# Rework of the trailing TensorE microbenchmark block in bench(): new width/offset sweeps, paired-segment orders, and row- and column-tiled fp32 matmuls

A Trainium2 kernel in Tile, reviewed for correctness before it was run.

## The reference

~~~python
import math
import jax, jax.numpy as jnp
from jax import lax
import numpy as np
D_MODEL = 1024
BATCH = 1
SEQ = 512
DEPTH = 2
CTX_LEN = 256
GRID_W = 64
N_EVEN = (DEPTH + 1) // 2
N_ODD = DEPTH // 2
EPS = 1e-6
D_FOURIER = D_MODEL // 2
N_FOURIER_GROUPS = 4
FOURIER_GROUP_DIM = D_FOURIER // N_FOURIER_GROUPS
D_HYENA = D_MODEL // 2
HYENA_EMB_DIM = 33
HYENA_BANDS = (HYENA_EMB_DIM - 1) // 2
HYENA_FILTER_WIDTH = 64
HYENA_TARGET = 1e-2
HYENA_FAST_DECAY_PCT = 0.3
HYENA_SLOW_DECAY_PCT = 1.5
HYENA_MIN_DECAY = math.log(HYENA_TARGET) / HYENA_FAST_DECAY_PCT
HYENA_MAX_DECAY = math.log(HYENA_TARGET) / HYENA_SLOW_DECAY_PCT
MLA_HEADS = 16
Q_LORA_RANK = 256
KV_LORA_RANK = 128
QK_NOPE_DIM = 64
QK_ROPE_DIM = 32
V_HEAD_DIM = 64
QK_HEAD_DIM = QK_NOPE_DIM + QK_ROPE_DIM
ROPE_THETA = 10000.0
Q_BLOCK = 128
D_FF = 2816
kernel_name = 'hybrid_fourier_hyena_mla_dit_block'
def _f32(a):
    return a.astype(jnp.float32)
def _rms_norm(x, g):
    x32 = _f32(x)
    y = x32 * lax.rsqrt(jnp.mean(x32 * x32, axis=-1, keepdims=True) + EPS)
    return (y * _f32(g)).astype(x.dtype)
def _dwconv3(x, w, b):
    xp = jnp.pad(x, ((0, 0), (1, 1), (0, 0)))
    return xp[:, :-2] * w[0] + xp[:, 1:-1] * w[1] + xp[:, 2:] * w[2] + b
def _adaln(cond, w_mod, b_mod):
    mod = jax.nn.silu(cond) @ w_mod + b_mod
    return jnp.split(mod[:, None, :], 6, axis=-1)
def _modulate(h, shift, scale):
    return h * (1 + scale) + shift
def _hyena_filter_spectrum(L, w1, b1, w2, b2, w3, b3, w4, freq):
    pos = jnp.arange(L, dtype=jnp.float32)
    t = pos / max(L - 1, 1)
    bands = jnp.linspace(1e-4, HYENA_BANDS - 1, HYENA_BANDS, dtype=jnp.float32)
    ang = (2.0 * math.pi / L) * pos[:, None] * bands[None, :]
    z = jnp.concatenate([t[:, None], jnp.cos(ang), -jnp.sin(ang)], axis=-1)
    f = _f32(freq)
    h = jnp.sin(f * (z @ _f32(w1) + _f32(b1)))
    h = jnp.sin(f * (h @ _f32(w2) + _f32(b2)))
    h = jnp.sin(f * (h @ _f32(w3) + _f32(b3)))
    h = h @ _f32(w4)
    deltas = jnp.linspace(HYENA_MIN_DECAY, HYENA_MAX_DECAY, D_HYENA, dtype=jnp.float32)
    decay = jnp.exp(-t[:, None] * jnp.abs(deltas)[None, :])
    h_fwd = h[:, :D_HYENA] * decay
    h_bwd = h[:, D_HYENA:] * decay
    two_sided = jnp.concatenate([h_fwd, jnp.zeros((1, D_HYENA), jnp.float32), h_bwd[:0:-1]], axis=0)
    two_sided = two_sided / jnp.sum(jnp.abs(two_sided), axis=0, keepdims=True)
    return jnp.fft.rfft(two_sided, axis=0)
def _long_conv(u, spectrum, bias):
    L = u.shape[1]
    u32 = _f32(u)
    y = jnp.fft.irfft(jnp.fft.rfft(u32, n=2 * L, axis=1) * spectrum[None], n=2 * L, axis=1)[:, :L]
    return (y + u32 * _f32(bias)).astype(u.dtype)
def _fourier_hyena_mixer(h, w_in, w_out, conv_w, conv_b, w1, b1, w2, b2, w3, b3, w4, freq, hy_bias):
    B, L, _ = h.shape
    proj = h @ w_in
    u_f = _f32(proj[..., :D_FOURIER]).reshape(B, L, N_FOURIER_GROUPS, FOURIER_GROUP_DIM)
    y_f = jnp.fft.fft2(u_f, axes=(1, 3), norm='ortho').real.reshape(B, L, D_FOURIER).astype(h.dtype)
    u_h = _dwconv3(proj[..., D_FOURIER:], conv_w, conv_b)
    x0, x1, v = jnp.split(u_h, 3, axis=-1)
    spectrum = _hyena_filter_spectrum(L, w1, b1, w2, b2, w3, b3, w4, freq)
    y_h = x0 * _long_conv(v * x1, spectrum, hy_bias)
    return jnp.concatenate([y_f, y_h], axis=-1) @ w_out
def _rope_2d(x, rope):
    cos_r, sin_r, cos_c, sin_c = rope
    q4 = QK_ROPE_DIM // 4
    half = QK_ROPE_DIM // 2
    def rot(xa, cos, sin):
        x1, x2 = xa[..., :q4], xa[..., q4:]
        cos = cos[None, :, None, :]
        sin = sin[None, :, None, :]
        return jnp.concatenate([x1 * cos - x2 * sin, x1 * sin + x2 * cos], axis=-1)
    out = jnp.concatenate([rot(x[..., :half], cos_r, sin_r), rot(x[..., half:], cos_c, sin_c)], axis=-1)
    return out.astype(x.dtype)
def _mla_queries(a_q, q_a_norm, w_uq, q_norm, rope):
    B, L, _ = a_q.shape
    q = (_rms_norm(a_q, q_a_norm) @ w_uq).reshape(B, L, MLA_HEADS, QK_HEAD_DIM)
    q = _rms_norm(q, q_norm)
    if rope is not None:
        q = jnp.concatenate([q[..., :QK_NOPE_DIM], _rope_2d(q[..., QK_NOPE_DIM:], rope)], axis=-1)
    return q
def _mla_keys_values(a_kv, kv_a_norm, w_ukv, k_norm, rope):
    B, L, _ = a_kv.shape
    ckv = _rms_norm(a_kv[..., :KV_LORA_RANK], kv_a_norm)
    k_pe = a_kv[..., KV_LORA_RANK:]
    kv = (ckv @ w_ukv).reshape(B, L, MLA_HEADS, QK_NOPE_DIM + V_HEAD_DIM)
    k_nope, v = kv[..., :QK_NOPE_DIM], kv[..., QK_NOPE_DIM:]
    k_pe = jnp.broadcast_to(k_pe[:, :, None, :], (B, L, MLA_HEADS, QK_ROPE_DIM))
    k = _rms_norm(jnp.concatenate([k_nope, k_pe], axis=-1), k_norm)
    if rope is not None:
        k = jnp.concatenate([k[..., :QK_NOPE_DIM], _rope_2d(k[..., QK_NOPE_DIM:], rope)], axis=-1)
    return k, v
def _attend_blocks(q, k, v):
    B, S, H, Dq = q.shape
    nb = S // Q_BLOCK
    qb = q.reshape(B, nb, Q_BLOCK, H, Dq).transpose(1, 0, 2, 3, 4)
    scale = QK_HEAD_DIM ** -0.5
    def one(qblk):
        s = jnp.einsum('bqhd,bkhd->bhqk', qblk, k, preferred_element_type=jnp.float32) * scale
        p = jax.nn.softmax(s, axis=-1).astype(v.dtype)
        return jnp.einsum('bhqk,bkhv->bqhv', p, v)
    o = lax.map(one, qb)
    return o.transpose(1, 0, 2, 3, 4).reshape(B, S, H * V_HEAD_DIM)
def _conv_ffn(h, w_up, conv_w, conv_b, w_down):
    gate, val = jnp.split(h @ w_up, 2, axis=-1)
    return (jax.nn.silu(_dwconv3(gate, conv_w, conv_b)) * val) @ w_down
def setup_inputs(seed: int = 0) -> dict:
    key = jax.random.key(seed)
    ks = iter(jax.random.split(key, 40))
    def nrm(shape, scale):
        return scale * jax.random.normal(next(ks), shape, jnp.float32)
    def gain(shape):
        return 1.0 + 0.02 * jax.random.normal(next(ks), shape, jnp.float32)
    D = D_MODEL
    return {
        'x': nrm((BATCH, SEQ, D), 1.0),
        'c': nrm((BATCH, D), 1.0),
        'ctx': nrm((BATCH, CTX_LEN, D), 1.0),
        'c_ctx': nrm((D,), 1.0),
        'norm1': gain((DEPTH, D)),
        'norm2': gain((DEPTH, D)),
        'w_mod': nrm((DEPTH, D, 6 * D), 0.5 * D ** -0.5),
        'b_mod': nrm((DEPTH, 6 * D), 0.01),
        'ffn_w_up': nrm((DEPTH, D, 2 * D_FF), D ** -0.5),
        'ffn_conv_w': nrm((DEPTH, 3, D_FF), 3 ** -0.5),
        'ffn_conv_b': nrm((DEPTH, D_FF), 0.01),
        'ffn_w_down': nrm((DEPTH, D_FF, D), D_FF ** -0.5),
        'fh_w_in': nrm((N_EVEN, D, D_FOURIER + 3 * D_HYENA), D ** -0.5),
        'fh_w_out': nrm((N_EVEN, D_FOURIER + D_HYENA, D), (D_FOURIER + D_HYENA) ** -0.5),
        'hy_conv_w': nrm((N_EVEN, 3, 3 * D_HYENA), 3 ** -0.5),
        'hy_conv_b': nrm((N_EVEN, 3 * D_HYENA), 0.01),
        'hy_filt_w1': nrm((N_EVEN, HYENA_EMB_DIM, HYENA_FILTER_WIDTH), HYENA_EMB_DIM ** -0.5),
        'hy_filt_b1': nrm((N_EVEN, HYENA_FILTER_WIDTH), 0.1),
        'hy_filt_w2': nrm((N_EVEN, HYENA_FILTER_WIDTH, HYENA_FILTER_WIDTH), HYENA_FILTER_WIDTH ** -0.5),
        'hy_filt_b2': nrm((N_EVEN, HYENA_FILTER_WIDTH), 0.1),
        'hy_filt_w3': nrm((N_EVEN, HYENA_FILTER_WIDTH, HYENA_FILTER_WIDTH), HYENA_FILTER_WIDTH ** -0.5),
        'hy_filt_b3': nrm((N_EVEN, HYENA_FILTER_WIDTH), 0.1),
        'hy_filt_w4': nrm((N_EVEN, HYENA_FILTER_WIDTH, 2 * D_HYENA), HYENA_FILTER_WIDTH ** -0.5),
        'hy_freq': gain((N_EVEN, HYENA_FILTER_WIDTH)),
        'hy_bias': nrm((N_EVEN, D_HYENA), 0.5),
        'mla_w_in': nrm((N_ODD, D, Q_LORA_RANK + KV_LORA_RANK + QK_ROPE_DIM), D ** -0.5),
        'mla_q_a_norm': gain((N_ODD, Q_LORA_RANK)),
        'mla_w_uq': nrm((N_ODD, Q_LORA_RANK, MLA_HEADS * QK_HEAD_DIM), Q_LORA_RANK ** -0.5),
        'mla_kv_a_norm': gain((N_ODD, KV_LORA_RANK)),
        'mla_w_ukv': nrm((N_ODD, KV_LORA_RANK, MLA_HEADS * (QK_NOPE_DIM + V_HEAD_DIM)), KV_LORA_RANK ** -0.5),
        'mla_q_norm': gain((N_ODD, QK_HEAD_DIM)),
        'mla_k_norm': gain((N_ODD, QK_HEAD_DIM)),
        'mla_w_o': nrm((N_ODD, MLA_HEADS * V_HEAD_DIM, D), (MLA_HEADS * V_HEAD_DIM) ** -0.5),
    }
def reference(x, c, ctx, c_ctx, norm1, norm2, w_mod, b_mod, ffn_w_up, ffn_conv_w, ffn_conv_b, ffn_w_down,
              fh_w_in, fh_w_out, hy_conv_w, hy_conv_b, hy_filt_w1, hy_filt_b1, hy_filt_w2, hy_filt_b2,
              hy_filt_w3, hy_filt_b3, hy_filt_w4, hy_freq, hy_bias, mla_w_in, mla_q_a_norm, mla_w_uq,
              mla_kv_a_norm, mla_w_ukv, mla_q_norm, mla_k_norm, mla_w_o):
    L = x.shape[1]
    ROWS = L // GRID_W
    rows = jnp.broadcast_to(jnp.arange(ROWS, dtype=jnp.float32)[:, None], (ROWS, GRID_W)).reshape(-1)
    cols = jnp.broadcast_to(jnp.arange(GRID_W, dtype=jnp.float32)[None, :], (ROWS, GRID_W)).reshape(-1)
    n_freq = QK_ROPE_DIM // 4
    inv_freq = ROPE_THETA ** (-jnp.arange(n_freq, dtype=jnp.float32) / n_freq)
    ang_r = rows[:, None] * inv_freq[None, :]
    ang_c = cols[:, None] * inv_freq[None, :]
    rope = (jnp.cos(ang_r), jnp.sin(ang_r), jnp.cos(ang_c), jnp.sin(ang_c))
    for i in range(DEPTH):
        last = i == DEPTH - 1
        odd = i % 2 == 1
        j = i // 2
        sh1, sc1, g1, sh2, sc2, g2 = _adaln(c, w_mod[i], b_mod[i])
        hx = _modulate(_rms_norm(x, norm1[i]), sh1, sc1)
        if (not last) or odd:
            csh1, csc1, cg1, csh2, csc2, cg2 = _adaln(c_ctx[None, :], w_mod[i], b_mod[i])
            hc = _modulate(_rms_norm(ctx, norm1[i]), csh1, csc1)
        if not odd:
            fh = (fh_w_in[j], fh_w_out[j], hy_conv_w[j], hy_conv_b[j], hy_filt_w1[j], hy_filt_b1[j],
                  hy_filt_w2[j], hy_filt_b2[j], hy_filt_w3[j], hy_filt_b3[j], hy_filt_w4[j], hy_freq[j], hy_bias[j])
            yx = _fourier_hyena_mixer(hx, *fh)
            if not last:
                yc = _fourier_hyena_mixer(hc, *fh)
        else:
            w_in = mla_w_in[j]
            q_args = (mla_q_a_norm[j], mla_w_uq[j], mla_q_norm[j])
            kv_args = (mla_kv_a_norm[j], mla_w_ukv[j], mla_k_norm[j])
            a_x = hx @ w_in
            q_x = _mla_queries(a_x[..., :Q_LORA_RANK], *q_args, rope)
            k_x, v_x = _mla_keys_values(a_x[..., Q_LORA_RANK:], *kv_args, rope)
            a_c = hc @ (w_in if not last else w_in[:, Q_LORA_RANK:])
            k_c, v_c = _mla_keys_values(a_c[..., -(KV_LORA_RANK + QK_ROPE_DIM):], *kv_args, None)
            k_all = jnp.concatenate([k_x, k_c], axis=1)
            v_all = jnp.concatenate([v_x, v_c], axis=1)
            yx = _attend_blocks(q_x, k_all, v_all) @ mla_w_o[j]
            if not last:
                q_c = _mla_queries(a_c[..., :Q_LORA_RANK], *q_args, None)
                yc = _attend_blocks(q_c, k_c, v_c) @ mla_w_o[j]
        ffn = (ffn_w_up[i], ffn_conv_w[i], ffn_conv_b[i], ffn_w_down[i])
        x = x + g1 * yx
        x = x + g2 * _conv_ffn(_modulate(_rms_norm(x, norm2[i]), sh2, sc2), *ffn)
        if not last:
            ctx = ctx + cg1 * yc
            ctx = ctx + cg2 * _conv_ffn(_modulate(_rms_norm(ctx, norm2[i]), csh2, csc2), *ffn)
    return x
_drawn_inputs = setup_inputs
def setup_inputs(seed=0):
    import zlib
    import numpy as np
    out = dict(_drawn_inputs(seed))
    spreads = {}
    factors = {'ctx': 14.558,
     'norm1': 8.0,
     'norm2': 50.4,
     'b_mod': 3.847,
     'ffn_conv_b': 192.99,
     'hy_conv_b': 25.702,
     'hy_filt_b1': 8.0,
     'hy_filt_b2': 8.0,
     'hy_filt_b3': 8.0,
     'hy_freq': 8.0,
     'mla_q_a_norm': 200.0,
     'mla_kv_a_norm': 200.0,
     'mla_q_norm': 200.0,
     'mla_k_norm': 200.0}
    for name, (base, spread) in spreads.items():
        noise = np.random.default_rng([zlib.crc32(name.encode()), seed]).standard_normal(out[name].shape)
        drawn = base * np.exp(spread * noise) if base else spread * noise
        out[name] = __import__('jax').numpy.asarray(drawn.astype(out[name].dtype))
    for name, factor in factors.items():
        out[name] = (out[name] * factor).astype(out[name].dtype)
    return out
~~~

## The kernel before

This version passed the check below.

Parts that the change does not touch are left out, as marked.

~~~python
import math
from contextlib import ExitStack
import numpy as np
import concourse.bass as bass
import concourse.tile as tile
from concourse import mybir
F32 = mybir.dt.float32
F32R = mybir.dt.float32r
BF16 = mybir.dt.bfloat16
I32 = mybir.dt.int32
AF = mybir.ActivationFunctionType
ALU = mybir.AluOpType
AX = mybir.AxisListType
PSUM = bass.MemoryType.PSUM
P = 128
D = 1024
KD = 8
T = 512
C = 256
C0 = 514
TW = 772
NF = 22
GROUPS = ((0, 8), (8, 16), (16, 22))
EPS = 1e-6
MAGIC = 12582912.0
TWO_PI = 2.0 * math.pi
PI_LO = float(np.nextafter(np.float32(math.pi), np.float32(0)))
ORDER = """
# ... lines 29 to 37 left out
SPLIT = (0,)
# ... lines 39 to 50 left out
COLS, NCOLS = _columns()
FILTER_ORDER = """
# ... lines 53 to 60 left out
MIX_ORDER = """
# ... lines 62 to 69 left out
class Builder:
# ... lines 71 to 77 left out
    def pool(self, name, bufs=1, space=None, side=None):
# ... lines 79 to 85 left out
        p = st.enter_context(self.tc.tile_pool(name=name, bufs=bufs, **kw))
# ... lines 87 to 91 left out
    def t(self, pool, shape, dt=F32, tag=None, bufs=None):
        kw = {"bufs": bufs} if bufs is not None else {}
        return pool.tile(shape, dt, tag=tag, name=self.nm(tag), **kw)
# ... lines 95 to 191 left out
    def gemv_dve(self, i, jt, conds=(0, 1), raw=None):
        nc = self.nc
        raw = raw or self.wraw(self.I["wmodT"][i, jt])
        for j in conds:
            junk = self.t(self.sbp, [P, D], BF16, "junk", 1)
            acc = self.t(self.sm, [P, 1], F32, "gacc", 4)
            nc.vector.scalar_tensor_tensor(junk, raw, 1.0, self.sb[:, j, :], op0=ALU.mult, op1=ALU.mult, accum_out=acc)
            nc.vector.tensor_tensor(self.mod[i][:, jt, j : j + 1], acc, self.col(f"bm_{i}", jt), op=ALU.add)
    def make_A(self, i, k, conds=(0, 1), a=0, b=8):
        for j in conds:
            o, _ = COLS[f"n{k + 1}_{i}"]
            sc = self.mod[i][:, 24 * k + 8 + a : 24 * k + 8 + b, j]
            self.nc.vector.scalar_tensor_tensor(self.A[i][k][:, j, a:b], sc, 1.0, self.pcol[:, o + a : o + b], op0=ALU.add, op1=ALU.mult)
    def norm(self, i, k, x, hh, hl, c0, n, tp):
        nc = self.nc
        j = 1 if c0 >= C0 else 0
        nj = n // P
        box = {}
        def stat(d, pos=None, apart=False):
            pos = d if pos is None else pos
            sq = tp()
# ... lines 213 to 218 left out
            else:
                nc.vector.tensor_tensor(box["sq"][:, :n], box["sq"][:, :n], sq[:, :n], op=ALU.add)
        def fold():
            rt = self.ms()
            for b in range(nj):
                nc.tensor.matmul(rt[:, b : b + 1], box["sq"][:, P * b : P * b + P], self.ones32[:, 0:1], start=True, stop=True)
            s = self.t(self.sm, [P, 24], F32, "nrm_s", 4)
            if "s" in box:
                nc.vector.scalar_tensor_tensor(s[:, :nj], rt[:, :nj], 1.0 / D, box["s"][:, :nj], op0=ALU.mult, op1=ALU.add)
            else:
                nc.vector.tensor_scalar(s[:, :nj], rt[:, :nj], 1.0 / D, EPS, op0=ALU.mult, op1=ALU.add)
            box["s"] = s
        def fin(keep=False, step=None):
            if step != 1:
                fold()
# ... lines 234 to 236 left out
        def spread(keep):
            R = self.ms()
            for b in range(n // P):
                nc.tensor.matmul(R[:, P * b : P * b + P], box["r"][:, b : b + 1].to_broadcast([P, P]), self.ident, start=True, stop=True)
            if keep:
                o = (tp if keep is True else keep)()
                nc.scalar.copy(o[:, :n], R[:, :n])
                R = o
            box["R"] = R
        def scaled(d):
            A, B = self.A[i][k][:, j, :], self.mod[i][:, 24 * k : 24 * k + 8, j]
            u = box[d] = tp()
            nc.vector.scalar_tensor_tensor(u[:, :n], x[d][:, c0 : c0 + n], A[:, d : d + 1], box["R"][:, :n], op0=ALU.mult, op1=ALU.mult)
            return nc.scalar.activation(hh[d][:, c0 : c0 + n], u[:, :n], AF.Identity, bias=B[:, d : d + 1])
        def low(d):
            B = self.mod[i][:, 24 * k : 24 * k + 8, j]
            return nc.vector.scalar_tensor_tensor(hl[d][:, c0 : c0 + n], box.pop(d)[:, :n], B[:, d : d + 1], hh[d][:, c0 : c0 + n].bitcast(F32),
                                                  op0=ALU.add, op1=ALU.subtract)
        def apply(d, step=None):
# ... lines 256 to 261 left out
    def norm_hook(self, first, second):
# ... lines 263 to 281 left out
        def take(n):
            while len(taken) < min(n, len(done)):
                s2(done[len(taken)], len(taken), True)
                taken.append(1)
        def rest():
            take(KD)
            f2()
            for d in range(KD):
                a2(d)
        rest.steps = take, f2, a2
        return hook, rest
    def zero_pads(self, tiles):
# ... lines 294 to 296 left out
    def conv3(self, dst, src, w0, w1, w2, b, n, act=None):
        nc = self.nc
        nc.scalar.activation(dst[:, :n], src[:, :n], AF.Identity, scale=w1, bias=b)
        nc.vector.scalar_tensor_tensor(dst[:, 1:n], src[:, 0 : n - 1], w0, dst[:, 1:n], op0=ALU.mult, op1=ALU.add)
        nc.vector.scalar_tensor_tensor(dst[:, 0 : n - 1], src[:, 1:n], w2, dst[:, 0 : n - 1], op0=ALU.mult, op1=ALU.add)
    def sine(self, ps, b):
        nc = self.nc
        v = nc.vector
        n = 384
        a = self.t(self.S2, [P, 512], F32, "s2")
# ... lines 307 to 317 left out
    def filter_mlp(self):
# ... lines 319 to 325 left out
        def layer(l, h, step):
            if step == 0:
                ps = self.ms()
                K = 66 if l == 0 else P
                nc.tensor.matmul(ps[:, :384], fw[:K, l, :], (zT if l == 0 else h)[:K, :384], start=True, stop=True)
                return ps
            if step == 1:
# ... lines 333 to 336 left out
    def filter_w4(self):
# ... lines 338 to 341 left out
        self.nc.scalar.copy(f, t)
    def proj_k(self, ps, wt, hh, hl, k):
        w = slice(128 * k, 128 * k + 128)
        for s in (slice(0, 512), slice(512, TW)):
            self.mm3(ps[:, s], wt[0][:, w], wt[1][:, w], hh[k][:, s], hl[k][:, s], k == 0, k == KD - 1)
    def mixer(self):
        nc, I = self.nc, self.I
        v = nc.vector
        self.S2 = self.pool("S2", bufs=19)
        xp = self.pool("xp", side="right")
# ... lines 352 to 356 left out
        for nh in (512.0, 256.0):
            self.onesN[nh] = self.t(self.pf, [P, 1], F32, f"on{int(nh)}")
            v.memset(self.onesN[nh], nh)
        self.altr = self.t(self.pf, [P, 1], F32R, "altr")
# ... lines 361 to 367 left out
        ENG = mybir.EngineType
        with self.tc.manual_schedule(engines={ENG.PE, ENG.DVE, ENG.SP, ENG.Activation}):
# ... lines 370 to 379 left out
            def spare(n):
                for _ in range(n):
                    nc.tensor.matmul(ps3[2][:, 512:768], self.ident, warm, start=True, stop=True)
            pa = layer(0, None, 0)
            spare(8)
            for d in range(KD):
                s1(d)
            for d in range(KD):
                s2(d)
            f1(True, 0)
            spare(5)
            f2(True, 0)
            spare(3)
            f1(True, 1)
            g0 = self.gemv_pe(0, 0, wm[0])
            wm.append(self.gemv_raw(2))
            f2(True, 1)
            h = layer(0, layer(0, pa, 1), 2)
            g0()
# ... lines 399 to 499 left out
        def f_dec(t):
            dec[int(t)] = tp()
            nc.sync.dma_start(dec[int(t)], I["decay"][int(t)])
        def f_taps(t):
            ps = q_["m" + t] = self.mm()
            r0, c = 64 * (int(t) // 3), 128 * (int(t) % 3)
            for q in range(2):
                w = slice(512 * q, 512 * q + 512)
                nc.tensor.matmul(ps[:, w], h3[r0 : r0 + 64, c : c + 128], self.w4[r0 : r0 + 64, w], start=True, stop=True)
        def f_mul(c, t):
            q_[f"s{c}" + t] = tp()
            v.tensor_tensor(q_[f"s{c}" + t], q_["m" + t][:, 512 * c : 512 * c + 512], dec[int(t)], op=ALU.mult)
        def f_row(t):
            q_["row" + t] = tp()
            v.tensor_tensor(q_["row" + t][0:1, :], q_["s0" + t][0:1, :], q_["s1" + t][0:1, :], op=ALU.add)
        def f_row2(t):
            for c in range(2):
                nc.scalar.activation(q_[f"s{c}" + t][0:1, :], q_["row" + t][0:1, :], AF.Copy, scale=0.5)
        ah = {}
        def f_hi(t):
# ... lines 520 to 534 left out
        def f_sum(s_):
            rt, f = self.ms(), q_["f4" if s_ == "c" else "f0"]
            for b in range(4):
                nc.tensor.matmul(rt[:, b : b + 1], f[:, P * b : P * b + P], self.onesN[256.0 if s_ == "c" else 512.0], start=True, stop=True)
            q_["rt" + s_] = rt
        def f_rec(s_):
            q_["rc" + s_] = self.t(self.sm, [P, 24], F32, "fsum")
            v.reciprocal(q_["rc" + s_][:, 0:4], q_["rt" + s_][:, 0:4])
        def f_spread(s_):
            R = q_["sp" + s_] = self.ms()
            for b in range(4):
                nc.tensor.matmul(R[:, P * b : P * b + P], q_["rc" + s_][:, b : b + 1].to_broadcast([P, P]), self.ident, start=True, stop=True)
        def f_scale(s_):
            q_["S" + s_] = self.t(self.pf, [P, 512], F32, "S")
# ... lines 549 to 553 left out
        def f_spec(c, n):
# ... lines 555 to 558 left out
            for i, t in enumerate(ts):
                w = slice(256 * i + 128 * c, 256 * i + 128 * c + 128)
                self.mm3(q_["p" + n][:, 512 * c : 512 * c + 512], th[:, w], tl[:, w], ah[t][c][0], ah[t][c][1], i == 0, i == len(ts) - 1)
        key = lambda n: (0 if n[0] == "c" else 2) + int(n[1])
        def f_part(c, n):
            q_[f"h{c}" + n] = tp()
# ... lines 565 to 569 left out
        def f_ny(s_):
            ps = q_["ny" + s_] = self.ms()
            ts = tiles[s_]
            for i, t in enumerate(ts):
                for q in range(2):
                    nc.tensor.matmul(ps[0:1, :], self.altr, ah[t][0][q], start=i == 0 and q == 0, stop=i == len(ts) - 1 and q == 1)
        def f_ny2(s_):
            t_ = q_["n" + s_] = tp()
# ... lines 578 to 598 left out
        def f_silu():
            for j in range(2):
                nc.scalar.activation(self.sb[:, j, :], self.sb[:, j, :], AF.Silu)
        steps = {"RG": f_gl, "R": f_load, "WH": f_wh, "WL": f_wl, "D": f_dec, "MM": f_taps, "RR": f_row, "Z": f_row2, "HI": f_hi, "LO": f_lo,
                 "AB": f_abs, "MX": f_max, "Q": f_add, "CS": f_sum, "RC": f_rec, "SS": f_spread, "S": f_scale, "SQ": f_skip_add, "NY": f_ny, "ND": f_ny2, "G": f_g,
                 "PMa": lambda t: f_mul(0, t), "PMb": lambda t: f_mul(1, t), "SPA": lambda n: f_spec(0, n), "SPB": lambda n: f_spec(1, n),
                 "SDA": lambda n: f_part(0, n), "SDB": lambda n: f_part(1, n), "KA": lambda n: f_keep(0, n), "KB": lambda n: f_keep(1, n),
                 "P": lambda n: f_proj(int(n[0]), int(n[1])), "CA": lambda n: f_conv("A", int(n)), "CB": lambda n: f_conv("B", int(n)), "CC": lambda n: f_conv("C", int(n)),
                 "SK": lambda n: f_skip((256.0, 512.0)[int(n) - 1])}
        def f_step(s_):
            if s_ == "SB":
# ... lines 610 to 612 left out
            elif s_[0] == "U":
                nc.scalar.copy(Uf[int(s_[1])], ps3[int(s_[1])][:, :TW])
            else:
                k = max((k for k in steps if s_.startswith(k)), key=len)
                steps[k](s_[len(k) :])
        with self.tc.manual_schedule(engines={ENG.PE, ENG.DVE, ENG.Activation, ENG.Pool}):
            for s_ in FILTER_ORDER.split():
                f_step(s_)
        for n in ("c0", "c1", "x0"):
# ... lines 622 to 639 left out
        def turn(i, f):
            pt = self.mm()
            for k in range(6):
                nc.tensor.transpose(pt[:, 128 * k : 128 * k + 128], f[:, 128 * k : 128 * k + 128], self.ident)
            src = pt[:, 0:768].rearrange("p (a b) -> p a b", b=128)
            w = slice(128 * i, 128 * i + 128)
# ... lines 646 to 663 left out
        k_ = {}
        wt = {}
        pl = {}
        src = {"6": I["w_in"][6], "7": I["w_in"][7], "o0": I["w_out"][0], **{f"u{a}": I["utab"][a] for a in range(2)}, **{f"i{a}": I["itab"][a] for a in range(2)}}
        sx = lambda: self.t(pl["Sx"], [P, 512], F32, "sx")
        es = lambda: self.t(pl["Sx"], [P, 260], F32, "e", 4)
# ... lines 670 to 676 left out
        def chunk(n):
            o = 520 * int(n[1])
            return o, min(520, tabs[n[0]][1] - o)
        def WH(n):
            raw = k_["raw" + n]
            h, l = self.t(self.W, [P, 1024], F32R, "wh"), self.t(self.W, [P, 1024], F32R, "wl")
            self.hi(h, raw)
            wt[n] = h, l, raw
        def WL(n):
            h, l, raw = wt[n]
            self.lo(l, raw, h)
        def P11():
            k_["ps11"] = proj(11)
        def PP(m, q):
            if q == 0:
                k_[f"ps{m}"] = self.mm()
            for k in (2 * q, 2 * q + 1):
                self.proj_k(k_[f"ps{m}"], wt[str(m)], hh, hl, k)
        def HP():
            self.close("hp")
# ... lines 697 to 724 left out
        def T3():
            pt, f = self.mm(), k_["f"]
            for k in range(6):
                nc.tensor.transpose(pt[:, 128 * k : 128 * k + 128], f[:, 128 * k : 128 * k + 128], self.ident)
            k_["pt"] = pt[:, 0:768].rearrange("p (a b) -> p a b", b=128)
            self.close("tm")
# ... lines 731 to 735 left out
        Y = {"c": {}, "x": {}}
        def SP(s, ft):
            nt, kp, km = (1, 4, 5) if s == "c" else (2, 0, 2)
            th, tl, _ = wt[f"u{ft // 2}"]
            ps = k_[f"sp{s}{ft}"] = self.mm()
            even = ft < 2 if nt == 2 else ft == 0
# ... lines 742 to 766 left out
        def inv(s, i):
# ... lines 768 to 770 left out
            for half in range(2):
                for ft in range(nf):
# ... lines 773 to 775 left out
                    o = 512 * (ft % 2) + 256 * c
                    tb = [w_[:, o : o + n] for w_ in wt[f"i{ft // 2}"][:2]]
                    self.mm3(ps[:, n * half : n * half + n], yhi[:, w], ylo[:, w], tb[0], tb[1], ft == 0, ft == nf - 1)
        geo = lambda s: (128, C0) if s == "c" else (256, 0)
# ... lines 780 to 808 left out
        def FL(g):
            h, l = k_[f"fu{g}"]
            self.lo(l, Uf[g], h)
        seq = {0: (0, 4, None, 1, 256, 0), 4: (4, 2, math.sqrt(2.0), 2, 128, C0)}
        def F1(q, g):
            ps = k_[f"fa{q}{g}"] = self.mm()
            uh, ul = k_[f"fu{g}"]
            for a in range(seq[q][1]):
                c = 128 * (q + a) + (2 if q else 0)
                self.mm3(ps[:, 256 * a : 256 * a + 256], uh[:, c : c + 128], ul[:, c : c + 128], k_["csh"], k_["csl"], True, True)
        def F1H(q, g):
            n = 256 * seq[q][1]
            k_[f"pq{q}{g}"] = [self.t(pl["pF"], [P, n], F32R, f"pq{t_}{q}", 1) for t_ in "hl"]
            self.hi(k_[f"pq{q}{g}"][0], k_[f"fa{q}{g}"][:, :n], seq[q][2])
        def F1L(q, g):
            n, sc = 256 * seq[q][1], seq[q][2]
            h, l = k_[f"pq{q}{g}"]
            if sc is None:
# ... lines 827 to 829 left out
        def F2(q, g):
            _, nt, _, st_, n, _ = seq[q]
            ps = k_[f"fb{q}{g}"] = self.mm()
            h, l = [t_.rearrange("p (a b) -> p a b", b=256) for t_ in k_[f"pq{q}{g}"]]
# ... lines 834 to 844 left out
        def F2E(q, g):
            n = seq[q][4]
            e = k_[f"fe{q}{g}"] = es()
            nc.scalar.copy(e[:, : n + 1], k_[f"fb{q}{g}"][:, : n + 1])
        def F2S(q, g):
            n, c0 = seq[q][4:]
            e, ps, y = k_[f"fe{q}{g}"], k_[f"fb{q}{g}"], Uf[g][:, c0 : c0 + 2 * n]
            v.tensor_tensor(y[:, :n], e[:, :n], ps[:, 512 : 512 + n], op=ALU.subtract)
# ... lines 853 to 858 left out
        def O(ks):
            if 4 in ks:
                k_["o"] = self.mm()
            h, l, _ = wt["o0"]
            for k in ks:
                w = slice(128 * k, 128 * k + 128)
                self.mm3(k_["o"][:, 0:512], h[:, w], l[:, w], yh[k][:, 0:512], yl[k][:, 0:512], k == 4, k == 3)
        def step(s):
# ... lines 867 to 872 left out
            elif s[0] == "P" and s[1] in "67":
                PP(int(s[1]), int(s[2]))
            elif s[0] == "C":
                conv(int(s[2:]), s[1])
            elif s[:2] in ("SC", "SX"):
                SP(s[1].lower(), int(s[2]))
            elif s[1] in "AB" and s[0] in "DQYL" and len(s) == 4:
                {"D": DD, "Q": QQ, "Y": YY, "L": LL}[s[0]]("AB".index(s[1]), s[2], int(s[3]))
            elif s[:2] in ("IC", "IX"):
                {"": inv, "E": IE, "S": IS, "M": IM, "H": IH, "L": IL}[s[2:-1]](s[1].lower(), int(s[-1]))
            elif s[:2] in ("TH", "TL"):
                (TH if s[1] == "H" else TL)(s[2:])
            elif s in ("OA", "OB0", "OB1", "OB2", "OB3"):
                O(range(4, KD) if s == "OA" else [int(s[2])])
            elif s[0] == "Z":
                (ZH if s[1] == "H" else ZL)(int(s[2]))
            elif s[0] == "F" and s[1] in "HL":
                (FH if s[1] == "H" else FL)(int(s[2]))
            elif s[0] == "P":
                (F1H if s[1] == "H" else F1L)(0, int(s[2]))
            elif s[:2] in ("GH", "GL"):
                (F1H if s[1] == "H" else F1L)(4, int(s[2]))
            else:
                {"A": F1, "B": F2, "E": F2E, "S": F2S}[s[1]](0 if s[0] == "F" else 4, int(s[2]))
        yh, yl = [None] * KD, [None] * KD
        with self.tc.manual_schedule(engines={ENG.PE, ENG.DVE, ENG.Activation, ENG.Pool}):
            for s in MIX_ORDER.split():
                step(s)
        self.close("Sx")
# ... lines 902 to 904 left out
        return yh, yl, k_["o"]
    def res_proj(self, i, sec, src_h, src_l, nk, wsrc, x, parts, hook=None, keep=None, ready=0, pre=None, there=False):
        nc = self.nc
        mod = self.mod[i]
# ... lines 909 to 922 left out
        for stage, part in enumerate(parts):
            for j, m in enumerate(second if stage else range(KD)):
# ... lines 925 to 937 left out
                for c, a, b in ((0, 0, T), (1, C0, C0 + C)):
                    a2, b2 = max(a, lo_c), min(b, hi_c)
                    if a2 < b2:
                        nc.vector.scalar_tensor_tensor(x[m][:, a2:b2], ps[:, a2:b2], mod[:, 8 * sec + m, c : c + 1], x[m][:, a2:b2],
                                                       op0=ALU.mult, op1=ALU.add)
                hook(stage, j, m)
    def ffn(self, i, x, hh, hl, width, segs, first_segs, late, fill=None, hook=None, rest=None, early=False):
        nc, I = self.nc, self.I
        v = nc.vector
        ap = self.pool(f"act{i}", bufs=10)
        tm = self.pool(f"ftm{i}", bufs=3)
        acts = {}
        keep = []
        def up(f):
# ... lines 952 to 958 left out
            pss = [self.mm(), self.mm()]
            for seg in (first_segs if f == 0 else [segs]):
                for k, q in [(k, q) for k in range(KD) for q in range(2)] if f == 0 else [(k, q) for q in range(2) for k in range(KD)]:
                    w = slice(128 * k, 128 * k + 128)
# ... lines 963 to 978 left out
        for gi, (f0, f1) in enumerate(GROUPS):
# ... lines 980 to 986 left out
            if gi == 2 and early:
                self.res_proj(i, 5, sh, sl, nk, wsrc, x, late, hook, keep, there=True)
            elif gi == 2 and late:
                keep = [(self.t(ap, [P, width], F32R, "ah"), self.t(ap, [P, width], F32R, "al")) for _ in range(4)]
                self.res_proj(i, 5, sh, sl, nk, wsrc, x, late, hook, keep)
            else:
                self.res_proj(i, 5, sh, sl, nk, wsrc, x, [segs])
        if rest:
            rest()
        self.close(f"ftm{i}")
        self.close(f"act{i}")
    def layer0(self):
# ... lines 999 to 1042 left out
        def ahook(stage, j, m):
            nhook(stage, j, m)
            if stage and j in (4, 5, 6):
                name, src = (("qa0", I["w_qa"][0]), ("qa1", I["w_qa"][1]), ("kv", I["w_kv"]))[j - 4]
                aw[name] = self.wload(src)
        self.ffn(0, x, hh, hl, TW, full, [[(0, 512)], [(512, 260)]], late, fill, ahook, early=True)
        self.close("sbp")
        self.dbg("x0", x)
        return x, hh, hl, rest.steps, aw
    def attention(self, x, hh, hl, steps, aw):
        nc, I = self.nc, self.I
        v = nc.vector
        ENG = mybir.EngineType
        sg = ((0, 512), (512, 260))
        tok = [128 * k for k in range(4)] + [C0, C0 + 128]
        dr = self.pool("dx", space=bass.MemoryType.DRAM)
# ... lines 1059 to 1063 left out
        K = [[self.t(pa, [P, TW], F32R if a in SPLIT else F32, f"K{a}{q}") for q in range(2)] for a in range(2)]
# ... lines 1065 to 1077 left out
        gg = [self.t(pt, [P, 256], F32, "gg", 2) for _ in range(2)]
        for g, row in zip(gg, ("gq", "gk")):
            nc.sync.dma_start(g, I[row].partition_broadcast(P))
        for d in range(KD):
            nc.sync.dma_start(xd[d], x[d][:, 0:T])
        self.zero_pads([kvh, kvl])
        take, f2, a2 = steps
        def squares(srcs, n):
            sq = [tp() for _ in srcs]
# ... lines 1087 to 1089 left out
        def turn(groups, nfeat):
            rt = self.ms()
            j = 0
            for sq, n in groups:
                for b in range(n // P):
                    for i, s in enumerate(sq):
                        nc.tensor.matmul(rt[:, j : j + 1], s[:, P * b : P * b + P], self.ones32[:, 0:1], start=i == 0, stop=i == len(sq) - 1)
                    j += 1
            return rt, j, nfeat
# ... lines 1099 to 1102 left out
        def spread(r, j0, n):
            R = self.ms()
            for b in range(n // P):
                nc.tensor.matmul(R[:, P * b : P * b + P], r[:, j0 + b : j0 + b + 1].to_broadcast([P, P]), self.ident, start=True, stop=True)
            o = tp()
            nc.scalar.copy(o[:, :n], R[:, :n])
# ... lines 1109 to 1113 left out
        with self.tc.manual_schedule(engines={ENG.PE, ENG.DVE, ENG.Activation, ENG.Pool}):
# ... lines 1115 to 1150 left out
            for tb, o, n in ((tabm, 0, 192), (tabx, 192, 64)):
                v.tensor_tensor(tb, tb, gg[0][:, o : o + n].rearrange("p (o f) -> p o f", o=1).to_broadcast([P, 4, n]), op=ALU.mult)
            for k in range(6):
                kx(k)
# ... lines 1155 to 1186 left out
            V = self.t(pV, [P, 6, 1536], F32, "V")
# ... lines 1188 to 1192 left out
            MS = lambda: self.t(psB, [P, 512], F32, "ms", 1)
            PV = lambda: self.t(psB, [P, 512], F32, "pv", 2)
# ... lines 1195 to 1205 left out
            def rotary():
                for j, c in enumerate(tok):
                    nc.tensor.matmul(rt[:, j : j + 1], sq[:, c : c + 128], self.ones32[0:32, 0:1], start=True, stop=True)
                for ps, (a, m) in zip(prot, sg):
                    nc.tensor.matmul(ps[:, :m], rot, kp[:, a : a + m], start=True, stop=True)
            def rotary_out():
                v.memset(ssp, EPS)
                v.tensor_scalar(ssp[:, 8:20].rearrange("p (a b) -> p a b", b=2), rt[:, 0:6].rearrange("p (a o) -> p a o", o=1).to_broadcast([P, 6, 2]),
                                1.0 / 96, EPS, op0=ALU.mult, op1=ALU.add)
                for a in range(2):
                    rows = slice(64, 128) if a == 0 else slice(0, 64)
                    for ps, (o, m) in zip(prot, sg):
                        self.hi(K[a][0][rows, o : o + m], ps[rows, :m])
                        if a in SPLIT:
# ... lines 1220 to 1249 left out
            def UK(c, p):
                c.k = K2()
                w = slice(128 * p, 128 * p + 128)
                for a, m in sg:
                    self.mm3(c.k[:, a : a + m], wuk[0][:, w], wuk[1][:, w], kvh[:, a : a + m], kvl[:, a : a + m], True, True)
            def KSQ(c, p):
                c.ks = self.t(pq, [P, TW], F32, "sq")
# ... lines 1257 to 1263 left out
            def KS(c, p):
                c.rt = MS()
                for j, t0 in enumerate(tok):
                    nc.tensor.matmul(c.rt[:, 2 * j : 2 * j + 2], c.ks[:, t0 : t0 + 128], ksel, start=True, stop=True)
            def RT(c, p):
                s = self.t(self.sm, [P, 24], F32, "nrm_s", 4)
# ... lines 1270 to 1277 left out
            def TR(c, p, a):
# ... lines 1279 to 1281 left out
                for t_ in range(4):
                    nc.tensor.transpose(tr[:, 128 * t_ : 128 * t_ + 128], c.t[:, t_, 128 * a : 128 * a + 128], self.ident)
            def QC(c, p, a):
                if a == 0:
# ... lines 1286 to 1293 left out
            def SC(c, p, a, j):
                ps = c.ps[a, j] = S1()
                k_, q = [t_[:, tok[j] : tok[j] + 128] for t_ in keys(p, a)], c.qT[a]
                if a in SPLIT:
                    self.mm3(ps, *k_, *q, True, True)
                else:
                    nc.tensor.matmul(ps, k_[0], q[0], start=True, stop=True)
            def EV(c, p, a, j):
                if j == 0:
# ... lines 1303 to 1319 left out
            def SU(c, p, a, h):
                mb = c.m[a][:, 1, :].rearrange("p (o q) -> p o q", o=1)
                v.tensor_tensor(c.S[a][h], c.S[a][h], mb.to_broadcast([P, 3, T]), op=ALU.subtract)
            def EX(c, p, a, h):
                nc.scalar.activation(c.S[a][h], c.S[a][h], AF.Exp)
            def VP(c, p, j, q):
                c.vp = getattr(c, "vp", {})
                ps = c.vp[j, q] = PV()
                w = slice(512 * q, 512 * q + 512)
                self.mm3(ps, kvh[:, tok[j] : tok[j] + 128], kvl[:, tok[j] : tok[j] + 128], wv[0][:, w], wv[1][:, w], True, True)
            def VE(c, p, j, q):
                dst = V[:, j, :].rearrange("p (a b c) -> p a b c", b=3, c=64)[:, 4 * q : 4 * q + 4, 0::2, :]
# ... lines 1332 to 1336 left out
            def PW(c, p, a, j):
                if j == 0:
                    c.P[a] = PV()
                o = 192 * p + 64 * a
                nc.tensor.matmul(c.P[a], V[:, j, o : o + 128], c.S[a][j // 3][:, j % 3, :], start=j == 0, stop=j == 5)
            def TZ(c, p, a):
                if a == 0:
# ... lines 1344 to 1358 left out
            def ZB(c, p):
                v.transpose(c.z, c.zr.rearrange("p (b o) -> p b o", o=1).to_broadcast([P, 16, 32]))
            def DV(c, p):
                v.tensor_tensor(c.O, c.O, c.z, op=ALU.mult)
# ... lines 1363 to 1389 left out
            ops = dict(QT=QT, SQ=SQ, TB=TB, TX=TX, RD=RD, UK=UK, KSQ=KSQ, KH=KH, KL=KL, KS=KS, RT=RT, U=U, TR=TR, QC=QC, QL=QL, SC=SC, EV=EV,
                       MA=MA, MB=MB, MC=MC, MD=MD, AR=AR, SU=SU, EX=EX, VP=VP, VE=VE, PW=PW, TZ=TZ, TO=TO, RC=RC, ZT=ZT, ZR=ZR, ZB=ZB, DV=DV, OH=OH, OL=OL,
                       WA=WA, WD=WD, XA=XA, XD=XD, WO=WO)
            only = dict(VP=(0,), VE=(0,), XA=(7,), XD=(7,), WO=(7,), WA=(2, 4, 6), WD=(2, 4, 6))
            steps = []
            for s in ORDER.split():
                name, off = s.split(":")
                f = name.rstrip("0123456789")
                steps.append((f, [int(n) for n in name[len(f):]], int(off)))
            done = ("QT", "SQ", "TB", "TX", "RD", "UK")
            QT(pairs[0], 0)
# ... lines 1401 to 1410 left out
            Sp = self.pool("Sp", bufs=6)
            for it in range(-max(s[2] for s in steps), KD - min(s[2] for s in steps)):
                for f, args, off in steps:
                    p = it + off
                    if 0 <= p < KD and p in only.get(f, (p,)) and (p or f not in done):
                        ops[f](pairs[p], p, *args)
        self.dbg("V", V)
        self.dbg("O", Oh, Ol)
# ... lines 1419 to 1421 left out
        return Oh, Ol, xd, wo["ps"]
    def layer1(self, x, hh, hl, steps, aw):
        nc, I = self.nc, self.I
        oh, ol, xd, pre = self.attention(x, hh, hl, steps, aw)
        nt = self.pool("nt", bufs=5)
        hp = self.pool("h2p")
# ... lines 1428 to 1432 left out
        for m in range(2):
            nc.vector.scalar_tensor_tensor(x[m], pre[:, 512 * m : 512 * m + 512], self.mod[1][:, 16 + m, 0:1], x[m], op0=ALU.mult, op1=ALU.add)
        self.close("psB")
        self.ps = self.pool("psA", space=PSUM)
        self.ms()
        half = [[(0, 256)], [(256, 256)]]
        hh = [self.t(hp, [P, T], F32R, f"hh{d}") for d in range(KD)]
        hl = [self.t(hp, [P, T], F32R, f"hl{d}") for d in range(KD)]
        hook, rest = self.norm_hook(*[self.norm(1, 1, x, hh, hl, c, 256, tp) for c in (0, 256)])
        self.res_proj(1, 2, oh, ol, KD, lambda m: I["w_o"][m], x, half, hook, ready=2)
        rest()
        self.close("pO")
        self.close("pa")
        self.dbg("xa1", x)
        self.ffn(1, x, hh, hl, T, [(0, T)], half, None)
        return x
    def build(self):
        nc = self.nc
        self.setup()
        x = self.layer1(*self.layer0())
        for d in range(KD):
            nc.sync.dma_start(self.out[d], x[d][:, 0:T])
        for n in ("xres", "h2p", "nt", "dx", "dr", "psA"):
            self.close(n)
        self.bench()
        for n in ("mbp", "mb", "sm", "W", "P0"):
            self.close(n)
    def bench(self):
        nc = self.nc
        mb = self.pool("mb")
        ps = self.pool("mbp", space=PSUM)
        w = self.t(mb, [P, 2048], F32R, "bw")
        m = self.t(mb, [P, 4096], F32R, "bm")
        wb = self.t(mb, [P, 512], BF16, "bwb")
        mbf = self.t(mb, [P, 2048], BF16, "bmb")
        nc.vector.memset(w.bitcast(F32), 0.5)
        nc.vector.memset(m.bitcast(F32), 0.25)
        nc.vector.memset(wb, 0.5)
        nc.vector.memset(mbf, 0.25)
        o = self.t(ps, [P, 4096], F32, "bo")
        W = lambda i, off=0, c=128, k=P: w[:k, off + 128 * i : off + 128 * i + c]
        M = lambda off, n=512, k=P: m[:k, off : off + n]
        O = lambda b=0, n=512, c=P: o[:c, 512 * b : 512 * b + n]
        def run(f, n=10, start=False):
            for i in range(n):
                a, b, c = f(i)
                nc.tensor.matmul(a, b, c, start=i == 0 or start, stop=i == n - 1 or start)
        A = lambda off, n, r=0: m[:, off : off + n]
        for j in (0, 0, 1, 2, 3, 4, 5, 6, 7, 8):
            run(lambda i: (O(), W(i % 8), M(16 * j)), 16)
        for j in (1, 2, 3, 4, 5, 6, 7):
            run(lambda i: (O(), W(i % 8, 16 * j), M(0)), 16)
        for j in (1, 2, 4):
            run(lambda i: (O(), W(i % 8, 16 * j), M(16 * j)), 16)
        for n in (256, 260, 264, 272, 280, 288):
            run(lambda i: (O(n=n), W(i % 8), M(0, n)), 16)
        def steps(n0, n1, mixed, pitch, o0=0, woff=0):
            hh, hl = 0, 2048
            for k in range(2):
                p3 = [(W(k, woff), hh), (W(k, woff), hl), (W(4 + k, woff), hh)]
                segs = [(0, o0, n0), (n0, 512, n1)]
                seq = [(p, sg) for p in p3 for sg in segs] if mixed else [(p, sg) for sg in segs for p in p3]
                for (wt, base), (c, oc, n) in seq:
                    nc.tensor.matmul(o[:, oc : oc + n], wt, m[:, base + pitch * k + c : base + pitch * k + c + n], start=True, stop=True)
        for args in ((512, 260, False, 800), (512, 260, True, 800), (512, 256, False, 768), (500, 272, False, 800, 12), (496, 276, False, 800, 16), (500, 272, True, 800, 12),
                     (512, 260, False, 776), (512, 260, False, 772), (512, 260, False, 800, 0, 16), (386, 386, False, 800), (496, 276, False, 784, 16)):
            for _ in range(2):
                steps(*args)
        run(lambda i: (O(), W(i % 8), m[:, 0:1024:2]), 16)
        run(lambda i: (O(), W(i % 8), m[:, 0:1].to_broadcast([P, 512])), 16)
def _f(a):
    return np.ascontiguousarray(a, dtype=np.float32)
def _pad_rows(a, n=P):
    o = np.zeros((n,) + a.shape[1:], np.float32)
    o[: a.shape[0]] = a
    return o
def constants():
    f32 = np.float32
    c = {}
    cst = np.zeros((P, 132), f32)
    cst[:, :128] = np.eye(P)
    cst[0::32, 128] = 1.0 / D
    for q in range(4):
        cst[32 * q, 129] = 1.0
        cst[32 * q + 1, 130] = 1.0
    cst[:, 131] = 1.0 - 2.0 * (np.arange(P) % 2)
    c["cst"] = cst
    zs, dec = [], []
    dl = np.abs(np.linspace(math.log(1e-2) / 0.3, math.log(1e-2) / 1.5, 512).astype(f32))
    for L in (T, C):
        pos = np.arange(L, dtype=f32)
        t = (pos / f32(L - 1)).astype(f32)
        bands = np.linspace(1e-4, 15, 16).astype(f32)
        ang = ((f32(TWO_PI / L) * pos)[:, None] * bands[None, :]).astype(f32)
        zs.append(np.concatenate([t[:, None], np.cos(ang), -np.sin(ang)], axis=1).astype(f32))
        dec.append(np.exp(-t[:, None] * dl[None, :]).astype(f32))
    z = np.concatenate(zs, 0).T
    c["zT"] = np.concatenate([z[:, :384], z[:, 384:]], 0)
    c["decay"] = np.concatenate(dec, 0).reshape(6, P, 512)
    N = 2 * T
    fo = np.concatenate([np.arange(0, 512, 4), np.arange(2, 512, 4), np.arange(1, 512, 2)]).reshape(4, P)
    fs = fo.copy()
    fs[0, 0] = 512
    t = np.arange(T)
    ft = np.zeros((4, P, 4, 2, P))
    for a in range(4):
        ang = TWO_PI * ((t[:, None] * fo[a][None, :]) % N) / N
        ft[a, :, :, 0, :] = np.cos(ang).reshape(4, P, P).transpose(1, 0, 2)
        ft[a, :, :, 1, :] = np.sin(ang).reshape(4, P, P).transpose(1, 0, 2)
    c["ftab"] = ft.reshape(4, P, 1024)
    th = 2 * np.arange(C) + 1
    ut = np.zeros((4, P, 2, 2, P))
    it = np.zeros((4, P, 2, C))
    for a in range(4):
        ac = TWO_PI * ((th[:, None] * fo[a][None, :]) % (2 * N)) / (2 * N)
# ... lines 1548 to 1565 left out
    rows, cols = np.repeat(np.arange(8), 64).astype(f32), np.tile(np.arange(64), 8).astype(f32)
# ... lines 1567 to 1590 left out
def layouts(x, c, ctx, c_ctx, norm1, norm2, w_mod, b_mod, ffn_w_up, ffn_conv_w, ffn_conv_b, ffn_w_down,
# ... lines 1592 to 1631 left out
    def ktile(w, n=P):
        K, M = w.shape
# ... lines 1634 to 1665 left out
def kernel(**inputs):
    import concourse.bacc as bacc
    from concourse.bass_utils import run_bass_kernel_spmd
    arrs = arrays_of(inputs)
    nc = bacc.Bacc("TRN2", target_bir_lowering=False, num_devices=1)
    I = {k: nc.dram_tensor(k, a.shape, mybir.dt.from_np(a.dtype), kind="ExternalInput").ap() for k, a in arrs.items()}
    out = nc.dram_tensor("out_0_dram", (KD, P, T), F32, kind="ExternalOutput").ap()
# ... lines 1673 to 1679 left out
~~~

## The change

The block that runs after the result has been stored is given a new set of matmul timing patterns. It sweeps moving widths of 128 to 384 columns at finer offsets, and times the split-precision triple in two segment orders with shifted second segments. It also times half-array fp32 matmuls placed in different row tiles and banks, 32- and 64-column tiles with an explicit `tile_position`, and very narrow fp32 and fp32r matmuls. The block's own data are constants and its PSUM output is never read, so the layer's result should be unchanged.

~~~diff
--- before.py
+++ after.py
@@ -1476,31 +1476,50 @@
         def run(f, n=10, start=False):
             for i in range(n):
                 a, b, c = f(i)
                 nc.tensor.matmul(a, b, c, start=i == 0 or start, stop=i == n - 1 or start)
-        A = lambda off, n, r=0: m[:, off : off + n]
-        for j in (0, 0, 1, 2, 3, 4, 5, 6, 7, 8):
-            run(lambda i: (O(), W(i % 8), M(16 * j)), 16)
-        for j in (1, 2, 3, 4, 5, 6, 7):
-            run(lambda i: (O(), W(i % 8, 16 * j), M(0)), 16)
-        for j in (1, 2, 4):
-            run(lambda i: (O(), W(i % 8, 16 * j), M(16 * j)), 16)
-        for n in (256, 260, 264, 272, 280, 288):
-            run(lambda i: (O(n=n), W(i % 8), M(0, n)), 16)
-        def steps(n0, n1, mixed, pitch, o0=0, woff=0):
-            hh, hl = 0, 2048
-            for k in range(2):
-                p3 = [(W(k, woff), hh), (W(k, woff), hl), (W(4 + k, woff), hh)]
-                segs = [(0, o0, n0), (n0, 512, n1)]
-                seq = [(p, sg) for p in p3 for sg in segs] if mixed else [(p, sg) for sg in segs for p in p3]
-                for (wt, base), (c, oc, n) in seq:
-                    nc.tensor.matmul(o[:, oc : oc + n], wt, m[:, base + pitch * k + c : base + pitch * k + c + n], start=True, stop=True)
-        for args in ((512, 260, False, 800), (512, 260, True, 800), (512, 256, False, 768), (500, 272, False, 800, 12), (496, 276, False, 800, 16), (500, 272, True, 800, 12),
-                     (512, 260, False, 776), (512, 260, False, 772), (512, 260, False, 800, 0, 16), (386, 386, False, 800), (496, 276, False, 784, 16)):
+        for j in (0, 0, 1, 2, 3, 4, 5, 6, 7):
+            run(lambda i: (O(n=256), W(i % 8), M(8 * j, 256)), 16)
+        for j in (0, 4, 6, 7):
+            run(lambda i: (O(n=384), W(i % 8), M(8 * j, 384)), 16)
+        for j in (0, 2, 4, 6):
+            run(lambda i: (O(n=192), W(i % 8), M(8 * j, 192)), 16)
+        for j in (0, 2, 4, 6):
+            run(lambda i: (O(n=128), W(i % 8), M(8 * j, 128)), 16)
+        for j in (0, 2, 4, 6):
+            run(lambda i: (O(n=260), W(i % 8), M(8 * j, 260)), 16)
+        def row(k, a, n, oc, d):
+            for wt, base in ((W(k), 0), (W(k), 2048), (W(8 + k), 0)):
+                nc.tensor.matmul(o[:, oc : oc + n], wt, m[:, base + a + d : base + a + d + n], start=True, stop=True)
+        for d in (0, 32, 48):
+            for k in range(8):
+                row(k, 64 * k, 512, 0, 0)
+            for k in range(8):
+                row(k, 64 * k + 512, 256, 512, d)
+        for d in (0, 48):
+            for k in range(4):
+                row(k, 64 * k, 512, 0, 0)
+                row(k, 64 * k + 512, 256, 512, d)
+        f = self.t(mb, [P, 2048], F32, "bf")
+        nc.vector.memset(f, 0.25)
+        H = lambda r, b: nc.tensor.matmul(o[:, 512 * b : 512 * b + 512], f[64 * r : 64 * r + 64, 0:128], f[64 * r : 64 * r + 64, 512:1024], start=True, stop=True)
+        for seq in ("00 01 00 01", "00 11 00 11", "00 12 01 13", "00 02 11 13"):
             for _ in range(2):
-                steps(*args)
-        run(lambda i: (O(), W(i % 8), m[:, 0:1024:2]), 16)
-        run(lambda i: (O(), W(i % 8), m[:, 0:1].to_broadcast([P, 512])), 16)
+                for q in seq.split():
+                    H(int(q[0]), int(q[1]))
+        for _ in range(4):
+            for b in range(4):
+                nc.tensor.matmul(o[32 * b : 32 * b + 32, 512 * b : 512 * b + 512], f[:, 32 * b : 32 * b + 32], f[:, 512:1024], start=True, stop=True, tile_position=(0, 32 * b))
+        for _ in range(4):
+            for b in range(4):
+                nc.tensor.matmul(o[0:32, 512 * b : 512 * b + 512], f[:, 32 * b : 32 * b + 32], f[:, 512:1024], start=True, stop=True)
+        for _ in range(4):
+            for b in range(2):
+                nc.tensor.matmul(o[64 * b : 64 * b + 64, 512 * b : 512 * b + 512], f[:, 64 * b : 64 * b + 64], f[:, 512:1024], start=True, stop=True, tile_position=(0, 64 * b))
+        for i in range(12):
+            nc.tensor.matmul(o[:, 2 * i : 2 * i + 2], f[:, 128 * (i % 8) : 128 * (i % 8) + 128], f[:, 0:2], start=True, stop=True)
+        for i in range(12):
+            nc.tensor.matmul(o[:, 512 + 2 * i : 514 + 2 * i], w[:, 128 * (i % 8) : 128 * (i % 8) + 128], m[:, 0:2], start=True, stop=True)
 def _f(a):
     return np.ascontiguousarray(a, dtype=np.float32)
 def _pad_rows(a, n=P):
     o = np.zeros((n,) + a.shape[1:], np.float32)
~~~

## The check

The check is the build for the chip, then a run in the instruction-level simulator with its race detector on. The run must end, and the outputs must be finite and agree with the reference within bounds. The ways it can end:

A. it passes
B. a data race: two accesses to the same memory (SBUF, PSUM or DRAM) that nothing orders, a PSUM bank conflict among them
C. a semaphore race: a wait that different increments can meet, or an increment or clear that is not ordered with a wait and can change what the wait sees
D. deadlock or hang: instructions wait on each other for ever, whether the build finds the cycle, the simulator stops, or the run times out
E. NaN or inf turns up in an output or on the way
F. wrong values: finite, but they differ from the reference by more than the check allows
G. a read of memory that was never written or still holds another tile's data, or an access out of bounds
H. the build refuses the kernel: no space, an operand or instruction that the hardware rules do not allow, or a check of the builder such as low-precision accumulation
I. the chip stops the program with an error

## The review, before the run

The change is confined to `bench()`, which `build()` calls after `nc.sync.dma_start(self.out[d], x[d][:, 0:T])` and after the `xres` to `psA` pools are closed. No new instruction writes `x` or `out`. Output values can only change if a reused SBUF slot is overwritten before the store has read it. Tile orders that through pool release, and `w` and `m` already depended on it.

**Space.** `mb` held `w` 8 KiB, `m` 16 KiB, `wb` 1 KiB and `mbf` 4 KiB per partition. The new `f` adds 8 KiB, for 37 KiB. The closed `xres` and `h2p` alone held more (8 × 512 × 4 B plus 16 × 2 KiB). `o` still takes all eight banks, as before.

**Bounds.**
- `W(8 + k)` with k = 7 ends at column 2048, exactly the width of `w`.
- The furthest read of `m` is 2048 + 960 + 48 + 256 = 3312, below 4096.
- `M(8 * j, 384)` ends at 440.
- The digits in `seq` give r in {0, 1} and b in {0..3}, so `f` rows stop at 128 and `o` columns at 2048.
- The last loops reach column 24 of banks 0 and 1.
- No output crosses a bank: 512-wide outputs start at multiples of 512, and `row` writes 0:512 and 512:768.

**Initialisation.** `nc.vector.memset(f, 0.25)` covers all of `f` before any matmul reads it, and Tile orders DVE to PE. `w` and `m` keep their memsets through `bitcast(F32)`.

**Accumulation groups.** `run` opens with `i == 0` and closes with `i == n - 1`. All sweeps lie in bank 0 and overlap, so they stay in order. Everything else uses `start=True, stop=True`, so no open group can lose its written-bits. Sums stay small: 128 × 0.5 × 0.25 × 16 = 256.

**Row tiles.** `H` runs K=64 at partitions 0 or 64, M=128, N=512. `f_taps` already issues that form with `r0` of 0 or 64 and no explicit position.

The Trainium skill's PSUM page says writes from different row tiles into one bank and quadrant at the same time collide, so the sequences need tracing:
- "00 11" and "00 12 01 13" pair the two row tiles on different banks.
- Bank 1 passes from row tile 0 to 1 at the boundary of the first two sequences, as r0→b1, r0→b0, r1→b1. The middle instruction needs row tile 0 again, so the first has finished streaming.
- Entering the third sequence gives r1→b1, r0→b0, r1→b2, r0→b1. Here r1→b2 separates the pair.
- Bank 2 later passes from r1 to r0, with r1→b3 in between.
- The last sequence returns bank 1 to r1 after r1→b3 and r0→b0.

No adjacent pair shares a bank across row tiles, and the skill's TensorE page says matmuls start and end in program order. A detector that treats row tiles as unordered could still object.

**Column tiles.** `tile_position=(0, 32 * b)` matches output partitions 32b with M=32, and `(0, 64 * b)` matches 64b with M=64. Row 0 matches the operands' start partition. Each tile has its own bank as well as its own quadrant. The operands are F32, not F32R, which avoids the forced full column group that the PSUM page mentions for float32r. The keyword is not used in the visible code, but the constants at `cst[32 * q, 129]` and `cst[32 * q + 1, 130]` suggest quadrant-placed outputs elsewhere. The M=32 loop without a position writes partitions 0:32, the default placement.

**Narrow widths.** fp32r at N=2 has even width and even start. The fp32 version at N=2 is close to existing N=1 matmuls against `ones32`. fp32r at N=128 and N=192 breaks no stated rule.

**Waits and slots.** No manual semaphores exist here. Each `mb` tag is allocated once, so no rotation can deadlock. The instruction count is about the same as before, near 700 matmuls.

The place that deserves the least trust is the tiled fp32 group: the explicit `tile_position` with partition 96, then the row-tile bank hand-overs.

Chances: A 84%, B 5%, C 1%, D 1%, E 0.5%, F 0.5%, G 1%, H 6%, I 1%.

Forecast: A.

## The result

The version failed with a data race.

~~~text
PsumBankConflict: PSUM bank conflict (core 0): PE WRITE(bo_2357_13440) and the earlier PE WRITE(bo_2357_13440) both use PSUM bank 1, partitions 0-31, and nothing orders them: the earlier instruction is PE instruction #8470 and engine PE is only synchronized with PE instructions through #7870. PSUM collision: two Tensor Engine matmuls from different row tiles (stationary operands at SBUF partitions 0 and 64, tiling mode 64x128) write the same PSUM bank quadrant (partitions 0-127 and 0-127) without ordering. The PE array runs different row tiles of one tiling mode concurrently; on trn2 this is NRT error 1004 (PSUM_COLLISION) at 4 or more fp32 columns per matmul and silently wrong sums at 1-2 columns. Order the two with a semaphore wait, or put them on different banks. (neuron-cc's scheduler fences such pairs, in a pass concourse does not run; Tile serializes the accesses to each PSUM bank.)
Prior Instruction I-14042 :  PE Matmult out=[dt.float32@bo_2357_13440_set+512:[[4096, 128], [1, 512]]] in=[dt.float32@bf_2358_14033_set+512:[[2048, 64], [1, 512]], dt.float32@bf_2358_14033_set:[[2048, 64], [1, 128]]] start_tensor_calc=True stop_tensor_calc=True tile_size=(64, 128) tile_position=(0, 0) 
Current Instruction I-14044 :  PE Matmult out=[dt.float32@bo_2357_13440_set+512:[[4096, 128], [1, 512]]] in=[dt.float32@bf_2358_14033_set+131584:[[2048, 64], [1, 512]], dt.float32@bf_2358_14033_set+131072:[[2048, 64], [1, 128]]] start_tensor_calc=True stop_tensor_calc=True tile_size=(64, 128) tile_position=(64, 0) 
~~~

## The repair

A later version passed the same check. Against the failing version:

~~~diff
--- before.py
+++ after.py
@@ -1496,19 +1496,19 @@
             for k in range(8):
                 row(k, 64 * k + 512, 256, 512, d)
         for d in (0, 48):
             for k in range(4):
                 row(k, 64 * k, 512, 0, 0)
                 row(k, 64 * k + 512, 256, 512, d)
         f = self.t(mb, [P, 2048], F32, "bf")
         nc.vector.memset(f, 0.25)
         H = lambda r, b: nc.tensor.matmul(o[:, 512 * b : 512 * b + 512], f[64 * r : 64 * r + 64, 0:128], f[64 * r : 64 * r + 64, 512:1024], start=True, stop=True)
-        for seq in ("00 01 00 01", "00 11 00 11", "00 12 01 13", "00 02 11 13"):
+        for seq in ("00 01 02 03", "00 14 01 15", "00 14 15 01 02 16"):
             for _ in range(2):
                 for q in seq.split():
                     H(int(q[0]), int(q[1]))
         for _ in range(4):
             for b in range(4):
                 nc.tensor.matmul(o[32 * b : 32 * b + 32, 512 * b : 512 * b + 512], f[:, 32 * b : 32 * b + 32], f[:, 512:1024], start=True, stop=True, tile_position=(0, 32 * b))
         for _ in range(4):
             for b in range(4):
                 nc.tensor.matmul(o[0:32, 512 * b : 512 * b + 512], f[:, 32 * b : 32 * b + 32], f[:, 512:1024], start=True, stop=True)
~~~

## Why

The lines at fault are the helper `H` and the list `("00 01 00 01", "00 11 00 11", "00 12 01 13", "00 02 11 13")`. In each pair the first digit picks the 64-row operand slice, so it picks row tile 0 or 64. The second digit picks the PSUM bank of `o`. The list lets both row tiles write the same bank.

The two instructions can be counted out:
- The five sweeps give 9 + 4 + 4 + 4 + 4 = 25 runs of 16, or 400 matmuls.
- The `row` loops give 144 + 48 = 192.
- Each string runs twice, so the first string gives eight `H` calls. The eighth is "01", row tile 0 into bank 1.
- The ninth and tenth calls open the second string. They are "00", row tile 0 into bank 0, and "11", row tile 64 into bank 1.

The message fits. I-14042 has `tile_position=(0, 0)` and output offset 512. I-14044, two numbers later, has `tile_position=(64, 0)` and the same output. No other row-0-to-row-64 hand-over in the list lies two calls apart on bank 1.

The eighth `H` call is matmul 400 + 192 + 8 = 600 of the block, and #8470 − #7870 = 600. Counting each matmul as one PE instruction, PE was synchronized only up to the last instruction before the block. Nothing inside the block gave it a later point.

A likely reason, by inference, is that no other engine ever reads `o`. In `f_taps`, DVE reads each result in `f_mul`, so reuse of that PSUM passes through another engine. In `bench()` every access to `o` is a PE write. The checker did not take PE issue order, or the bank-0 matmul in between, as order between two row tiles.

The same list has three later hand-overs. Bank 1 goes from row 64 back to row 0 entering the third string. Entering the fourth, bank 2 goes from row 64 to row 0 and bank 1 from row 0 to row 64. The run stopped at the first, so whether these would also be reported was not run.

The repair replaces the list with `("00 01 02 03", "00 14 01 15", "00 14 15 01 02 16")`. Row tile 0 now writes only banks 0 to 3, and row tile 64 only banks 4, 5 and 6. `o` is 4096 fp32 wide, so bank 6 is in range. No bank is shared, which is the "put them on different banks" remedy in the message. The conflicting pair is gone, not merely hidden from the check.

The second and third strings carry the repair, by moving every row-64 output off the row-0 banks. Spreading the first string over banks 0 to 3 was not needed, since that string uses row tile 0 alone. Dropping the fourth string removes a mixed pattern, though giving its row-64 entries private banks should also have served (not run).

The remaining loops, the explicit `tile_position` ones included, are unchanged and passed in the repaired version. They had no part in the fault. The runs do not settle whether I-14042 and I-14044 would really overlap in time, given the row-0 matmul between them.

## On a chip

The Trainium skill's PSUM page reports that two TensorE writes from different row tiles of one tiling mode into one bank and quadrant raise error 1004 at four or more fp32 columns, and it leaves the ordering to software; these matmuls write 512 columns. Nothing shown settles whether this pair, with a row-tile-0 matmul between, would overlap on silicon. Since `o` is never read, the harm would be the error status, not a wrong layer result.

## The review in hindsight

The review found the exact hand-over, "r0→b1, r0→b0, r1→b1", and then closed it with "The middle instruction needs row tile 0 again, so the first has finished streaming." That was a timing argument put in place of a synchronisation. Finished streaming is not finished writing, because the drain of one matmul overlaps the next.

It then tested the wrong condition: "No adjacent pair shares a bank across row tiles". Adjacency is not what the rule asks. The rule is that software must synchronise the two writes.

"the skill's TensorE page says matmuls start and end in program order" did not help either. Ordered starts and ends still allow two matmuls to run at once, which is the purpose of row tiling.

The missing question was which wait orders the pair. The code answers it: no other engine reads `o`, so no consumer stands between the two writes for PE to wait on. Citing `f_taps` showed that the K=64 form is legal, but its PSUM is read by DVE before reuse.

The review did write "A detector that treats row tiles as unordered could still object" and named "the row-tile bank hand-overs" as a weak spot. It gave B only 5%. The bounds, space and accumulation checks met no contradiction in either run.

## What to carry to other kernels

When matmuls start at different SBUF row offsets, list the PSUM banks that each row tile writes over the whole stretch in which PE waits for the completion of none of those writes, across the boundaries of loops and lists as well. Within one tiling mode, any bank and quadrant in two of the lists needs a wait that covers the earlier write's completion or an explicit drain, or a different bank; program order and an intervening matmul did not count as order here. Be most careful in blocks whose PSUM no other engine reads, because no consumer's wait separates the writes there.
